# A change to a kernel

A Trainium2 kernel in raw Bass. Each change is traced through the code before it is run; then its result is given, and at the end why.

## The inputs

From the reference program:

~~~python
D_MODEL = 1024
BATCH = 1
SEQ = 1024
DEPTH = 1
CTX_LEN = 256
GRID_W = 64
D_MIX = D_MODEL
MLSTM_HEADS = 4
MLSTM_HEAD_DIM = D_MODEL // 8
D_MLSTM = MLSTM_HEADS * MLSTM_HEAD_DIM
FOURIER_GROUPS = 8
FOURIER_GROUP_DIM = (D_MIX - D_MLSTM) // FOURIER_GROUPS
D_FOURIER = FOURIER_GROUPS * FOURIER_GROUP_DIM
N_DIRS = 2
N_GATE_COLS = N_DIRS * 2 * MLSTM_HEADS
D_IN_PROJ = 4 * D_MLSTM + N_GATE_COLS + D_FOURIER
SPLITS = (2 * D_MLSTM, 3 * D_MLSTM, 4 * D_MLSTM, 4 * D_MLSTM + N_GATE_COLS)
CHUNK = 128
CONV_K = 3
N_EXPERTS = 64
TOP_K = 8
D_EXPERT = D_MODEL // 4
ROUTED_SCALE = 2.5
EXPERT_BLOCK = 128
DEEPNORM_ALPHA = (2.0 * DEPTH) ** 0.25
DEEPNORM_BETA = (8.0 * DEPTH) ** -0.25
LN_EPS = 1e-5
kernel_name = "hybrid_mlstm_fourier_moe_diffusion_block"
_drawn_inputs = setup_inputs
def setup_inputs(seed: int = 0) -> dict:
    key = jax.random.key(seed)
    ks = jax.random.split(key, 24)
    def nrm(k, shape, scale):
        return scale * jax.random.normal(k, shape, jnp.float32)
    f_bias = jnp.linspace(3.0, 6.0, MLSTM_HEADS, dtype=jnp.float32)
    gate_b = jnp.stack([nrm(ks[9], (DEPTH, N_DIRS, MLSTM_HEADS), 0.1),
                        f_bias + nrm(ks[10], (DEPTH, N_DIRS, MLSTM_HEADS), 0.1)], axis=2)
    return {
        "x": nrm(ks[0], (BATCH, SEQ, D_MODEL), 1.0),
        "c": nrm(ks[1], (BATCH, D_MODEL), 1.0),
        "ctx": nrm(ks[2], (BATCH, CTX_LEN, D_MODEL), 1.0),
        "c_ctx": nrm(ks[3], (D_MODEL,), 1.0),
        "w_ada": nrm(ks[4], (DEPTH, D_MODEL, 6 * D_MODEL), 0.5 * D_MODEL ** -0.5),
        "b_ada": nrm(ks[5], (DEPTH, 6 * D_MODEL), 0.02),
        "w_in": nrm(ks[6], (DEPTH, D_MODEL, D_IN_PROJ), D_MODEL ** -0.5),
        "conv_w": nrm(ks[7], (DEPTH, CONV_K, CONV_K, 2 * D_MLSTM), 1.0 / CONV_K),
        "conv_b": nrm(ks[8], (DEPTH, 2 * D_MLSTM), 0.02),
        "gate_b": gate_b,
        "head_g": 1.0 + nrm(ks[11], (DEPTH, D_MLSTM), 0.02),
        "w_out": nrm(ks[12], (DEPTH, D_MIX, D_MODEL), DEEPNORM_BETA * D_MIX ** -0.5),
        "ln1_g": 1.0 + nrm(ks[13], (DEPTH, D_MODEL), 0.02),
        "ln1_b": nrm(ks[14], (DEPTH, D_MODEL), 0.02),
        "w_router": nrm(ks[15], (DEPTH, D_MODEL, N_EXPERTS), D_MODEL ** -0.5),
        "router_bias": nrm(ks[16], (DEPTH, N_EXPERTS), 0.01),
        "w_expert_gu": nrm(ks[17], (DEPTH, N_EXPERTS, D_MODEL, 2 * D_EXPERT), D_MODEL ** -0.5),
        "w_expert_down": nrm(ks[18], (DEPTH, N_EXPERTS, D_EXPERT, D_MODEL), DEEPNORM_BETA * D_EXPERT ** -0.5),
        "w_shared_gu": nrm(ks[19], (DEPTH, D_MODEL, 2 * D_EXPERT), D_MODEL ** -0.5),
        "w_shared_down": nrm(ks[20], (DEPTH, D_EXPERT, D_MODEL), DEEPNORM_BETA * D_EXPERT ** -0.5),
        "ln2_g": 1.0 + nrm(ks[21], (DEPTH, D_MODEL), 0.02),
        "ln2_b": nrm(ks[22], (DEPTH, D_MODEL), 0.02),
    }
def setup_inputs(seed=0):
    import zlib
    import numpy as np
    out = dict(_drawn_inputs(seed))
    spreads = {}
    factors = {'ctx': 7.257,
     'c_ctx': 5.605,
     'conv_b': 8.0,
     'head_g': 33.219,
     'ln2_g': 7.511,
     'ln2_b': 7.771}
    for name, (base, spread) in spreads.items():
        noise = np.random.default_rng([zlib.crc32(name.encode()), seed]).standard_normal(out[name].shape)
        drawn = base * np.exp(spread * noise) if base else spread * noise
        out[name] = __import__('jax').numpy.asarray(drawn.astype(out[name].dtype))
    for name, factor in factors.items():
        out[name] = (out[name] * factor).astype(out[name].dtype)
    return out
~~~

## The kernel

This version passes the check below. Parts that the changes do not touch are left out, as marked.

~~~python
from contextlib import ExitStack
import numpy as np
import concourse.bass as bass
from concourse import mybir
P = 128
D = 1024
KT = D // P
SEQ = 1024
CTX = 256
NTC = CTX // P
NTX = SEQ // P
NT = NTC + NTX
# ... lines 13 to 17 left out
NE = 64
TOPK = 8
DE = 256
XW = D + NE
# ... lines 22 to 28 left out
BIG = 1e30
# ... lines 30 to 37 left out
AX = mybir.AxisListType.X
# ... lines 39 to 42 left out
C_ID, C_REV, C_MF, C_MB, C_ONE, C_LT, C_IOTA, C_SEL = (i * P for i in range(8))
C_HALF = C_SEL + 8 * P
C_TOK = C_HALF + 16
C_P = C_TOK + 64
C_CD = C_P + 7
C_END = C_CD + 256
ARENA = 48192
def constant_tiles():
# ... lines 51 to 54 left out
    c[:, C_MF:C_MF + P] = np.where(p[:, None] <= p[None, :], 0, -BIG)
    c[:, C_MB:C_MB + P] = np.where(p[:, None] >= p[None, :], 0, -BIG)
# ... lines 57 to 62 left out
    c[:, C_TOK:C_TOK + 64] = np.repeat(p[:, None] + P * np.arange(8)[None, :] + 1, TOPK, axis=1)
# ... lines 64 to 82 left out
def build(nc, a, out):
    ctx = ExitStack()
    with ctx:
# ... lines 86 to 92 left out
        cst = sb("cst", C_END)
        A0, B0, C0, D0 = 0, 10240, 19496, 40000
        arena_base = (nc.sbuf_base + 31) // 32 * 32
        arena = sb("arena", ARENA)
        def at(o, n):
            return arena[:, o:o + n]
        ident = cst[:, C_ID:C_ID + P]
        rev = cst[:, C_REV:C_REV + P]
        ones = cst[:, C_ONE:C_ONE + P]
        iota = cst[:, C_IOTA:C_IOTA + P]
# ... lines 103 to 129 left out
        def overlay(name, o, cols, dt):
            return nc.alloc_sbuf_tensor_at(name, [P, cols], dt, offset=arena_base + 4 * o)
# ... lines 132 to 135 left out
        def bank(i):
            return psum[:, 512 * i:512 * i + 512]
        ada = [at(C0, 8192).rearrange("p (k n) -> p k n", k=8), at(C0 + 8192, 8192).rearrange("p (k n) -> p k n", k=8)]
# ... lines 139 to 141 left out
        wsum = [at(C0 + 4096 + 1024 * i, 1024) for i in range(2)]
        mrows = [arena[0:1, C0 + 9216 + 1024 * i:C0 + 10240 + 1024 * i] for i in range(3)] + [arena[0:1, B0 + 8192:B0 + 9216]]
        uT = at(A0, 10240).rearrange("p (k n) -> p k n", k=8)
        wf = at(C0 + 16396, 4096).rearrange("p (k n) -> p k n", k=8)
        fT = at(C0, 4096).rearrange("p (c n) -> p c n", c=4)
        FOLDS = [at(C0 + o, 1025) for o in (6144, 7172, 14600, 16920)]
        half_sum = at(C0 + 15628, 513)
        FOLD_AT = (0, 257, 513, 769)
        G = [at(C0 + o, 2048).rearrange("p (c s n) -> p c s n", c=4, s=4) for o in (4096, 17948)]
        GX = arena[0:1, C0 + 8200:C0 + 8712].rearrange("p (c n) -> p c n", c=4)
        CSW = 2 * NEV + 2 * NOD
        CS = at(C0 + 12288, 2 * CSW).rearrange("p (j n) -> p j n", j=2)
        CSX = arena[0:1, C0 + 12288 + 2 * CSW:C0 + 12288 + 2 * CSW + NEV]
        qtmp = at(C0 + 16400, 2 * 260).rearrange("p (b n) -> p b n", b=2)
# ... lines 156 to 161 left out
        qkT = at(C0, 8192).rearrange("p (c n) -> p c n", c=8)
        kTc = at(C0 + 8192, 1024).rearrange("p (c n) -> p c n", c=4)
        wvog = at(C0 + 9216, 8320).rearrange("p (k n) -> p k n", k=8)
# ... lines 165 to 168 left out
        def row(i):
            return arena[:, (D0, D0 + NR, D0 + 2 * NR, C0 + 17536, C0 + 17536 + NR)[i]:(D0, D0 + NR, D0 + 2 * NR, C0 + 17536, C0 + 17536 + NR)[i] + NR]
# ... lines 171 to 176 left out
        HB = C0 + 9216 + 3 * NR
# ... lines 178 to 182 left out
        hgB = at(C0 + 8192, 512)
        wout = at(C0, 8192).rearrange("p (k n) -> p k n", k=8)
# ... lines 185 to 189 left out
        tT = at(C0 + 8192, 8192).rearrange("p (k n) -> p k n", k=8)
        lnt = at(C0 + 16384, 2 * 1024).rearrange("p (b n) -> p b n", b=2)
        wr = at(C0 + 18432, 512).rearrange("p (k n) -> p k n", k=8)
        rbB = at(C0 + 18432 + 512, 64)
        KB = 2 * WE + 1024
        sc, bs, rp, wt, sl = (at(KB + i * 512, 512) for i in range(5))
        KC = KB + 8 * 512
        m8 = at(KC, 64)
        s8 = at(KC + 64, 64)
        ssum = at(KC + 128, 8)
        cnt, nbf, bend, bbase, zr, n2 = (at(KC + 136 + 64 * i, 64) for i in range(6))
        cnti = arena[:, KC + 520:KC + 584].bitcast(I32)
        p8 = at(KC + 584, 64)
        b8 = at(KC + 648, 64)
        s8i = arena[:, KC + 712:KC + 776].bitcast(I32)
        b8i = arena[:, KC + 776:KC + 840].bitcast(I32)
# ... lines 206 to 217 stand in the diff
        T_WORD, T_X = 0, P + 2
        pairs_rest = sb("pairs_rest", 3, I32, parts=1)
        sgL, hxL, hTL = (at(A0 + 8192 + 512 * i, 512).rearrange("p (b n) -> p b n", b=2) for i in range(3))
        hTL = hTL.rearrange("p b (k n) -> p b k n", k=2)
        wsgu = at(A0 + 2048, 4096).rearrange("p (k n) -> p k n", k=8)
        wsd = at(A0 + 6144, 2048).rearrange("p (k n) -> p k n", k=2)
        wsplit = overlay("split_weights", A0, 4 * WE, F32R)
        xg = at(4 * WE, 2 * XW).rearrange("p (b n) -> p b n", b=2)
        MX = 4 * WE + 2 * XW
        xh = overlay("split_rows", MX, 4 * 1024 + 4 * P, F32R)
# ... lines 228 to 231 left out
        raw = overlay("raw_weights", D0 - WE, 2 * WE, F32)
# ... lines 233 to 237 left out
        zsplit = overlay("split_results", A0, 4 * 1024, F32R)
# ... lines 239 to 245 left out
        hot = overlay("token_onehots", D0 - WE + 10240, 2 * SEQ, F32R)[:, :].rearrange("p (b j n) -> p b j n", b=2, j=NTX)
# ... lines 247 to 255 left out
        def word_of(engine, b):
            return engine.value_load(cols(tbl, b, 1), min_val=0, max_val=NE * P - 1)
# ... lines 258 to 265 left out
        MASK_READY, WT_READY, SLOTS_READY, EB_READY, IDX_READY = range(1, 6)
# ... lines 267 to 286 left out
        S = sem
        @block.sync
        def _(sp):
            sp.dma_start(ccol[:, :], a["cc"]).then_inc(S("c_in"), 16)
            for m in range(2):
                sp.dma_start(rows01[m], a["b_ada"][0:1, m * D:(m + 1) * D].to_broadcast([2, D])).then_inc(S("b_in"), 16)
# ... lines 293 to 300 left out
            sp.dma_start(cst[:, :], a["const"]).then_inc(S("const_in"), 16)
# ... lines 302 to 339 left out
            def load_job(x):
# ... lines 341 to 344 left out
                sp.dma_start(bcast[x % 3].rearrange("p v h n -> p (v h n)"), job_rows[d, s:s + 1, :].to_broadcast([P, 2 * DM])).then_inc(S(f"job_in{x % 3}"), 16)
# ... lines 346 to 348 left out
            sp.dma_start(hgB, a["head_g"].to_broadcast([P, DM])).then_inc(S("hg_in"), 16)
# ... lines 350 to 358 left out
            sp.dma_start(g1B, grow[0:1, :].to_broadcast([P, D])).then_inc(S("rows1_in"), 16)
            sp.dma_start(lg1, a["ln1_g"].to_broadcast([P, D])).then_inc(S("rows1_in"), 16)
            sp.dma_start(lb1, a["ln1_b"].to_broadcast([P, D])).then_inc(S("rows1_in"), 16)
            sp.wait_ge(S("mix_ready"), NTX)
            sp.dma_start(sh2B, grow[1:2, :].to_broadcast([P, D])).then_inc(S("rows1_in"), 16)
            sp.dma_start(sc2B, grow[2:3, :].to_broadcast([P, D])).then_inc(S("rows1_in"), 16)
# ... lines 365 to 368 left out
            for j in range(NTX):
# ... lines 370 to 372 left out
                if j == 4:
                    sp.wait_ge(S("mixt_done"), NTX)
                    sp.dma_start(wr, drows(a["w_router"], 0, NE)).then_inc(S("ws_in"), 16)
                    sp.dma_start(rbB, a["router_bias"].to_broadcast([P, NE])).then_inc(S("ws_in"), 16)
                    sp.dma_start(wsgu, drows(a["w_shared_gu"], 0, 2 * DE)).then_inc(S("ws_in"), 16)
                if j == 6:
                    sp.dma_start(wsd, a["w_shared_down"].rearrange("(p k) n -> p k n", k=2)).then_inc(S("ws_in"), 16)
# ... lines 380 to 385 left out
            def expert_of(o):
                return sp.value_load(cols(tbl, o + T_X, 1), min_val=0, max_val=NE - 1)
# ... lines 388 to 394 left out
            sp.wait_ge(S("route_step"), WT_READY)
            sp.dma_start(t_dram[0:SEQ, D:XW].rearrange("(t p) n -> p t n", p=P), wt.rearrange("p (t n) -> p t n", t=8)).then_inc(S("pad_out"), 16)
            for j in range(NTX):
# ... lines 398 to 402 left out
                if j == 6:
                    sp.wait_ge(S("sgu_done"), NTX)
# ... lines 405 to 411 left out
            pairs_of = sp.value_load(pairs_rest[0:1, 1:2], min_val=TOPK // NBUF, max_val=NE // NBUF)
# ... lines 413 to 428 left out
            filled_of = sp.value_load(pairs_rest[0:1, 2:3], min_val=TOPK, max_val=NE)
            sp.wait_ge(S("lo_split"), filled_of * 6)
            sp.dma_start(g2B, grow[3:4, :].to_broadcast([P, D])).then_inc(S("g2_in"), 16)
# ... lines 432 to 435 left out
            sp.dma_start(lg2, a["ln2_g"].to_broadcast([P, D])).then_inc(S("rows2_in"), 16)
            sp.dma_start(lb2, a["ln2_b"].to_broadcast([P, D])).then_inc(S("rows2_in"), 16)
            rest_of = sp.value_load(pairs_rest[0:1, 0:1], min_val=NE // 2 - 1, max_val=MAXB // 2 - 1)
# ... lines 439 to 450 left out
        def _(pool):
            def rstd_of(var_ready, v, col, done):
# ... lines 453 to 456 left out
                pool.tensor_tensor(rstd[:, col:col + 1], veps[:, col:col + 1], cst[:, C_HALF:C_HALF + 1], ALU.pow).then_inc(S(done), 1)
# ... lines 458 to 477 left out
            def head_rstd(g):
                b = slice(2 * g, 2 * g + 2)
                pool.wait_ge(S("hmv_ready"), 2 * g + 2)
                for op in (lambda: pool.tensor_scalar(hveps[:, b], hmv[:, b, :, 1], EPS, None, ALU.add),
                           lambda: pool.tensor_tensor(hrstd[:, b], hveps[:, b], cst[:, C_HALF:C_HALF + 8].rearrange("p (b h) -> p b h", b=2), ALU.pow),
# ... lines 483 to 487 left out
            def log_decay(x):
# ... lines 489 to 493 left out
                mask = cst[:, (C_MB if d else C_MF):(C_MB if d else C_MF) + P].unsqueeze(1).to_broadcast([P, 4, P])
                pool.tensor_tensor(logd[:, x % 2], rm[:, :, ::-1] if d else rm, mask, ALU.add).then_inc(S("logd_ready"), 1)
            for q, (s, d, t) in enumerate(JOBS):
# ... lines 497 to 501 left out
                pool.tensor_tensor(vw[:, q % 2], V[:, t], COL[:, c0:c0 + 4].unsqueeze(2).to_broadcast([P, 4, VW]), ALU.mult).then_inc(S("vw_ready"), 1)
# ... lines 503 to 505 left out
                    pool.wait_ge(S("hg_in"), 16)
                    pool.tensor_scalar(o, o, 1.0, 0.5, ALU.add, ALU.mult).then_inc(S("pool_step"), 1)
                    n["p"] += 1
                    pool.wait_ge(S("pool_step"), n["p"])
                    pool.tensor_tensor(o, o, hgB, ALU.mult).then_inc(S("og_ready"), 1)
            for g in range(NTX // 2):
                head_rstd(g)
            for j in range(NTX):
                rstd_of((S("y_mv"), j + 1), mvj[:, j % 2, 1:2], j % 2, "y_rstd")
                rstd_of((S("x1_mv"), j + 1), mvk[:, j % 2, 1:2], 2 + j % 2, "x1_rstd")
            pool.wait_ge(S("proj_done"), NTX)
# ... lines 517 to 527 stand in the diff
            pool.wait_ge(S("pad_out"), 16)
            def gather(col, p, nth):
                pool.tensor_copy(idxg[:, p:p + 1], idxT[:, col]).then_inc(S("idx_copied"), 1)
                pool.wait_ge(S("idx_copied"), nth)
                pool.sem_inc(S("passed"), 1)
                pool.indirect_dma_start(out=xg[:, p], out_offset=None, in_=t_dram[:, :],
                                        in_offset=bass.IndirectOffsetOnAxis(ap=idxg[:, p:p + 1], axis=0),
                                        bounds_check=SEQ - 1, oob_is_err=False).then_inc(S(f"gathered{p}"), 16)
            def add_rows(b, p, nth, before):
                pool.wait_ge(S("m_y"), b + 2)
# ... lines 538 to 550 left out
            rest = pool.value_load(pairs_rest[0:1, 0:1], min_val=NE // 2 - 1, max_val=MAXB // 2 - 1)
# ... lines 552 to 563 left out
            for j in range(NTX):
# ... lines 565 to 568 left out
                pool.tensor_tensor(rstd[:, j:j + 1], veps[:, j:j + 1], cst[:, C_HALF:C_HALF + 1], ALU.pow).then_inc(S("y_rstd"), 1)
        @block.scalar
        def _(act):
# ... lines 572 to 584 left out
            for i in range(8):
# ... lines 586 to 588 left out
                if i == 6:
                    act.wait_ge(S("front_dve"), MROW_READY_0 + 3)
                    act.dma_start(grow[0:3, :].rearrange("r n -> (r n)").unsqueeze(0), arena[0:1, C0 + 9216:C0 + 12288]).then_inc(S("mrow_out"), 16)
# ... lines 592 to 687 left out
            def shared_silu(j):
                act.wait_ge(S("sgu_done"), j + 1)
                act.activation(sgL[:, j % 2], bank(3 + j % 2)[:, 0:DE], ACT.Silu).then_inc(S("s_sg"), 1)
# ... lines 691 to 693 left out
            def shared_y(j):
                act.wait_ge(S("sdown_done"), j + 1)
                if j >= 2:
                    act.wait_ge(S(f"acc_out{j % 2}"), 16 * (j // 2))
                copy(yB[:, j % 2], psY).then_inc(S("sy_act"), 1)
            def shared_out(j):
                shared_hT(j)
                shared_y(j)
            def w_high(par, chunks):
                for c in chunks:
                    copy(cols(wsplit, (1 - par) * (2 * WE) + 1024 * c, 1024), cols(raw, (1 - par) * WE + 1024 * c, 1024)).then_inc(S("hi_split"), 1)
# ... lines 705 to 717 stand in the diff
            act.wait_ge(S("pad_out"), 16)
            act.wait_ge(S("gu_ready"), 1)
            w_high(0, range(2))
            shared_hT(NTX - 1)
            w_high(0, range(2, 4))
            act.wait_ge(S("dn_ready"), 1)
            w_high(0, range(4, 6))
            shared_y(NTX - 1)
            def x_high(b, p):
                act.wait_ge(S("m_xt"), b + 1)
# ... lines 728 to 773 left out
            rest = act.value_load(pairs_rest[0:1, 0:1], min_val=NE // 2 - 1, max_val=MAXB // 2 - 1)
# ... lines 775 to 793 left out
        def _(pe):
            mm = pe.matmul
            pe.wait_ge(S("sil_ready"), 1)
            for m in range(2):
                for kc in range(8):
                    if kc % 4 == 0:
                        pe.wait_ge(S(f"ada_in{2 * m + kc // 4}"), 16)
                    for h in range(2):
                        ins = mm(bank(4 + 2 * m + h)[0:2, :], silc[:, 2 * kc:2 * kc + 2], ada[m][:, kc, 512 * h:512 * h + 512], start=(kc == 0), stop=(kc == 7))
                ins.then_inc(S("ada_mm"), 1)
            def modulation_columns():
                pe.wait_ge(S("front_dve"), 2)
                for v in range(2):
                    for k in range(8):
                        o = 16 * v + 2 * k
                        ins = pe.transpose(bank(4)[:, o:o + 2], rows01[v][:, k::8], cst[0:2, C_ID:C_ID + 2])
# ... lines 810 to 826 left out
            for i in range(8):
# ... lines 828 to 830 left out
                for k in range(8):
                    ins = mm(bank(4 + i % 2), wf[:, k, P * c:P * c + P], uT[:, k, CTX + 512 * h:CTX + 512 * h + 512], start=(k == 0), stop=(k == 7))
                ins.then_inc(S("front_mm"), 1)
                if i in SUM_BEHIND:
# ... lines 835 to 838 left out
                    for h2 in range(2):
                        ins = mm(bank(ROWBANKS[g][h2])[0:1, :], ones[:, 0:1], wsum[g % 2][:, 512 * h2:512 * h2 + 512], start=True, stop=True)
                    ins.then_inc(S("ada_mm"), 1)
            pe.wait_ge(S("front_dve"), MROW_READY_0 + 3)
            for c in range(4):
                pe.wait_ge(S("folded"), c + 1)
                for j in range(2):
                    if c >= 2:
                        pe.wait_ge(S("ab_dve") if j else S("ab_act"), c - 1)
                    for g in range(4):
                        o = FOLD_AT[g] + P * j
                        ins = mm(bank(2 * (c % 2) + j)[:, P * g:P * g + P], FOLDS[c][:, o:o + P], cst[:, C_CD + P * (g % 2):C_CD + P * (g % 2) + P], start=True, stop=True)
                    ins.then_inc(S("front_mm"), 1)
            pe.wait_ge(S("front_evac"), 8)
            for c in range(4):
                ins = mm(bank(4)[0:1, P * c:P * c + P], FOLDS[c][:, 2 * P:2 * P + 1], cst[:, C_CD:C_CD + P], start=True, stop=True)
# ... lines 855 to 858 left out
            for c in range(4):
# ... lines 860 to 864 left out
                for g in range(4):
# ... lines 866 to 869 left out
                    for j in range(2):
                        ins = mm(y, G[j][:, c, g], CS[:, j, o:o + w], start=(j == 0), stop=(j == 1 and g > 0))
                    if g == 0:
                        ins = mm(y, GX[:, c], CSX, start=False, stop=True)
# ... lines 874 to 876 left out
            for q, (c, part) in enumerate(QKJOBS):
# ... lines 878 to 880 left out
                for k in range(8):
                    ins = mm(bank(q % 4)[:, 0:n], wqk[:, k, P * c:P * c + P], uT[:, k, o:o + n], start=(k == 0), stop=(k == 7))
                ins.then_inc(S("front_mm"), 1)
            pe.wait_ge(S("wvog_in"), 16)
            def values(t):
                if t >= 2:
                    pe.wait_ge(S("v_evac"), t - 1)
                for k in range(8):
                    ins = mm(bank(4 + t % 2), uT[:, k, P * t:P * t + P], wvog[:, k, 0:512], start=(k == 0), stop=(k == 7))
# ... lines 890 to 894 left out
            for r, (o0, o1, w) in enumerate(GATEPARTS):
                for k in range(8):
                    ins = mm(bank(r)[0:GP, 0:w], wgate[:, k], uT[:, k, o0:o0 + w], start=(k == 0), stop=(k == 7))
                ins.then_inc(S("g_done"), 1)
            def row_columns():
                pe.wait_ge(S("rows_exp"), 2)
                pe.wait_ge(S("front_dve"), COLA_READY)
                for s in range(NT):
                    ins = pe.transpose(bank(2 + s // 5)[:, GP * (s % 5):GP * (s % 5) + GP], colsA[:, P * s:P * s + P], cst[0:GP, C_ID:C_ID + GP])
                ins.then_inc(S("rows_mm"), 1)
                pe.wait_ge(S("rows_exp"), 4)
                for s in range(NT):
                    ins = pe.transpose(bank(7)[:, RP * s:RP * s + RP], colsB[:, P * s:P * s + P], cst[0:RP, C_ID:C_ID + RP])
                ins.then_inc(S("rows_mm"), 1)
                pe.wait_ge(S("front_dve"), DGL_READY)
                mm(bank(7)[:, RP * NT:RP * NT + NT * 8], cst[0:RP, C_ONE:C_ONE + P], dgl[0:RP, :], start=True, stop=True).then_inc(S("rows_mm"), 1)
            for t in range(NTC, NT):
                values(t)
                if t >= NTC:
                    if t > NTC:
                        pe.wait_ge(S("o_evac"), t - NTC)
                    for k in range(8):
                        ins = mm(bank(6), uT[:, k, P * t:P * t + P], wvog[:, k, 512:1024], start=(k == 0), stop=(k == 7))
# ... lines 918 to 935 left out
            def scores(x):
# ... lines 937 to 940 left out
                for h in range(4):
                    ins = mm(bank(x % 2)[:, P * h:P * h + P], qkT[:, 4 + h, P * c:P * c + P], qkT[:, h, P * c:P * c + P], start=True, stop=True)
                ins.then_inc(S("SD_done"), 1)
            def update(q, half, b):
                s, d, t = JOBS[q]
                for i in range(2):
                    h = 2 * half + i
                    ins = mm(bank(b)[:, 256 * i:256 * i + VW], kM[:, t, P * h:P * h + P], vw[:, q % 2, h], start=True, stop=True)
                ins.then_inc(S("U_half"), 1)
                return ins
            for q, (s, d, t) in enumerate(JOBS):
# ... lines 952 to 961 left out
                if x >= 0:
# ... lines 963 to 965 left out
                    for h in range(4):
                        o = psN[:, 512 * (h // 2) + 256 * (h % 2):512 * (h // 2) + 256 * (h % 2) + VW]
                        mm(o, Dt[:, x % 2, P * h:P * h + P], V[:, t, h], start=True, stop=False)
                        ins = mm(o, qI[:, x % 2, P * h:P * h + P], Cst[:, d, h], start=False, stop=True)
                    ins.then_inc(S("N_done"), 1)
            def project(j, ks):
                for h in range(2):
                    o = PROJ[j][:, 512 * h:512 * h + 512]
                    for k in ks:
                        ins = mm(o, mixT[:, k, P * j:P * j + P], wout[:, k, 512 * h:512 * h + 512], start=(k == 4), stop=(k == 3))
# ... lines 976 to 998 left out
            def t_transposes(i):
                pe.wait_ge(S("ln_ready"), i + 1)
                if i >= 1:
                    pe.wait_ge(S("mlp_evac"), TT_EVAC_0 + i)
                else:
                    pe.wait_ge(S("y_read"), 3)
                for k in range(8):
                    ins = pe.transpose(bank(k // 4)[:, P * (k % 4):P * (k % 4) + P], lnt[:, i % 2, k::8], ident)
                ins.then_inc(S("tt_done"), 1)
            for j in range(NTX):
                if j >= 3:
                    pe.wait_ge(S("y_read"), j - 1)
                    project(j, range(4, 8))
                project(j, range(4)).then_inc(S("proj_done"), 1)
                if j == 3:
# ... lines 1014 to 1032 stand in the diff
                pe.wait_ge(S("s_hT"), j + 1)
                if j >= 1:
                    pe.wait_ge(S("sy_act"), j)
                else:
                    pe.wait_ge(S("y_read"), NTX)
# ... lines 1038 to 1091 stand in the diff
                    pe.wait_ge(S("m_xb"), b)
                elif b == 1:
                    pe.wait_ge(S("sy_act"), NTX)
                elif b > 1:
                    pe.wait_ge(S("m_xb"), b)
                for k in range(8):
                    ins = pe.transpose(bank(5 + k // 4 if isinstance(b, int) and b == 1 else k // 4)[:, P * (k % 4):P * (k % 4) + P], xg[:, p, 0:D][:, k::8], ident)
                ins.then_inc(S("m_xt"), 1)
            def part(par, low, o):
                return cols(wsplit, (1 - par) * (2 * WE) + (WE * low + o), 512)
            def gate_up(b, p, par, e):
                pe.wait_ge(S("m_xb"), b + 1)
                for k in range(8):
# ... lines 1105 to 1107 left out
                    mm(bank(3 + p), xk, part(par, 0, 512 * k), start=(k == 0), stop=False)
                    mm(bank(3 + p), xk, part(par, 1, 512 * k), start=False, stop=False)
                    ins = mm(bank(3 + p), xl, part(par, 0, 512 * k), start=False, stop=(k == 7))
# ... lines 1111 to 1116 left out
            def down(b, par, e, first=5):
# ... lines 1118 to 1123 left out
                for h in range(2):
                    for k in range(2):
                        hk, hl = (x[:, P * k:P * k + P] for x in (hTh, hTl))
                        o = 4096 + 1024 * k + 512 * h
                        mm(bank(first + h), hk, part(par, 0, o), start=(k == 0), stop=False)
                        mm(bank(first + h), hk, part(par, 1, o), start=False, stop=False)
                        ins = mm(bank(first + h), hl, part(par, 0, o), start=False, stop=(k == 1))
# ... lines 1131 to 1145 left out
            rest = pe.value_load(pairs_rest[0:1, 0:1], min_val=NE // 2 - 1, max_val=MAXB // 2 - 1)
# ... lines 1147 to 1154 left out
            for j in range(NTX):
# ... lines 1156 to 1159 left out
                if by_pe:
# ... lines 1161 to 1165 left out
                    for h in range(2):
                        mm(y[h], alphaI, x1_in[j][:, 512 * h:512 * h + 512], start=True, stop=False)
                for b in range(2):
                    pe.wait_ge(S("z_split"), b + 1)
                    for h in range(2):
                        mm(y[h], hot[:, b, j], zh[b][:, 512 * h:512 * h + 512], start=(b == 0 and not by_pe), stop=False)
                        mm(y[h], hot[:, b, j], zl[b][:, 512 * h:512 * h + 512], start=False, stop=False)
                pe.wait_ge(S("y_ready"), j + 1)
                for h in range(2):
                    ins = mm(y[h], ident, yres[j][:, 512 * h:512 * h + 512], start=False, stop=True)
                ins.then_inc(S("y_acc"), 1)
        @block.vector
        def _(dve):
            n = {"c": 0}
            def link(ins):
                n["c"] += 1
                ins.then_inc(S("dve_step"), 1)
                dve.wait_ge(S("dve_step"), n["c"])
            tt, ts, stt = dve.tensor_tensor, dve.tensor_scalar, dve.scalar_tensor_tensor
# ... lines 1185 to 1188 left out
            def norm(t):
                dve.wait_ge(S("rstd_ready"), t + 1)
                ts(xin[t], xin[t], mv[:, 2 * t:2 * t + 1], rstd[:, t:t + 1], ALU.subtract, ALU.mult).then_inc(S("xn_ready"), 1)
            def u_evac(g):
                t0, nt = GROUPS[g]
                w = 0 if g else 1
                for k in range(1, 8, 2):
                    dve.wait_ge(S("tr_done"), 8 * g + k + 1)
                    ts(uT[:, k, P * t0:P * (t0 + nt)], bank((8 * g + k) % 4)[:, 0:P * nt], modc[:, 16 + 2 * k + w:17 + 2 * k + w],
                       modc[:, 2 * k + w:2 * k + w + 1], ALU.mult, ALU.add).then_inc(S("uT_dve"), 1)
            def measure(t):
                dve.wait_ge(S(f"x_in{XG[t]}"), 16 * XG.count(XG[t]))
# ... lines 1201 to 1223 left out
            def weigh_rows(i):
# ... lines 1225 to 1231 left out
                for kc in range(4):
                    c = silc[:, 2 * (4 * half + kc):2 * (4 * half + kc) + 1]
                    src = piece[i % 2][:, kc, :]
                    ins = stt(acc, src, c, acc, ALU.mult, ALU.add) if half or kc else ts(acc, src, c, None, ALU.mult)
# ... lines 1236 to 1251 left out
            def fold(c):
                dve.wait_ge(S("front_evac"), 2 * c + 2)
                a_, b_, diff = fT[:, c, 0:512], fT[:, c, 512:1024], fT[:, c, 0:513]
                link(tt(half_sum[:, 0:512], a_, b_, ALU.add))
                link(tt(a_, a_, b_, ALU.subtract))
                link(dve.memset(fT[:, c, 512:513], 0.0))
                tt(FOLDS[c][:, 0:257], half_sum[:, 0:257], half_sum[:, 512:255:-1], ALU.add)
                tt(FOLDS[c][:, 257:513], half_sum[:, 0:256], half_sum[:, 512:256:-1], ALU.subtract)
                tt(FOLDS[c][:, 513:769], diff[:, 0:256], diff[:, 512:256:-1], ALU.subtract)
                tt(FOLDS[c][:, 769:1025], diff[:, 1:257], diff[:, 511:255:-1], ALU.add).then_inc(S("folded"), 1)
# ... lines 1262 to 1274 left out
            for c in range(4):
# ... lines 1276 to 1278 left out
                tt(m[:, 0:513:2], bank(bk)[:, 0:NEV], qtmp[:, 0, 0:NEV], ALU.subtract)
                tt(m[:, 1022:512:-2], bank(bk)[:, 1:NEV - 1], qtmp[:, 0, 1:NEV - 1], ALU.add).then_inc(S("front_dve"), 1)
                dve.wait_ge(S("front_evac"), QTMP_READY_0 + 2 * c + 2)
                tt(m[:, 1:512:2], bank(bk + 2)[:, 0:NOD], qtmp[:, 1, 0:NOD], ALU.subtract)
                tt(m[:, 1023:512:-2], bank(bk + 2)[:, 0:NOD], qtmp[:, 1, 0:NOD], ALU.add).then_inc(S("front_dve"), 1)
            nq = 0
            for c in range(8):
# ... lines 1286 to 1289 left out
                for tap in range(9):
                    src = cbuf[c % 2][:, tap // 3:tap // 3 + 16, tap % 3:tap % 3 + 64]
                    w = convw[:, 9 * c + tap:9 * c + tap + 1]
                    ins = ts(cacc, src, w, None, ALU.mult) if tap == 0 else stt(cacc, src, w, cacc, ALU.mult, ALU.add)
                    if tap < 8 or c >= 4:
                        link(ins)
                if c >= 4:
                    if c >= 5:
                        dve.wait_ge(S("siluc_done"), c - 4)
                    for tap in range(3):
                        src = cbufc[:, tap:tap + 256]
                        w = convw[:, 9 * c + 3 + tap:9 * c + 4 + tap]
                        ins = ts(caccc, src, w, None, ALU.mult) if tap == 0 else stt(caccc, src, w, caccc, ALU.mult, ALU.add)
# ... lines 1303 to 1311 left out
            for r, (o0, o1, w) in enumerate(GATEPARTS):
                dve.wait_ge(S("g_done"), r + 1)
                ts(Ra[0:4, o0:o0 + w], bank(r)[0:4, 0:w], gateb[0:4, 0:1], None, ALU.add)
                ins = ts(Ra[32:36, o1:o1 + w], bank(r)[32:36, 0:w][:, ::-1], gateb[32:36, 0:1], None, ALU.add)
            link(ins)
            dve.wait_ge(S("rl_step"), RF_EVAC)
            ts(Rf, Rf, gateb[0:RP, 1:2], None, ALU.add).then_inc(S("front_dve"), 1)
# ... lines 1319 to 1323 left out
            link(tt(Ra, Ra, Rb, ALU.subtract))
            for s in range(NT):
                sl_ = slice(P * s, P * s + P)
                link(dve.tensor_tensor_scan(Rm[:, sl_], Ra[:, sl_], Ra[:, sl_], mprev[0:RP, s:s + 1], ALU.max, ALU.max))
                link(tt(mprev[0:RP, s + 1:s + 2], Rb[:, P * s + P - 1:P * s + P], Rm[:, P * s + P - 1:P * s + P], ALU.add))
# ... lines 1329 to 1334 left out
            tt(v3(Rw), v3(Ra), v3(Rm)[:, :, P - 1:P].to_broadcast([RP, NT, P]), ALU.subtract).then_inc(S("front_dve"), 1)
            stt(Re, Rb, -1.0, Rm, ALU.mult, ALU.subtract).then_inc(S("front_dve"), 1)
            dve.wait_ge(S("front_dve"), E_READY)
            tt(v3(Ri), mprev[0:RP, 0:NT].unsqueeze(2).to_broadcast([RP, NT, P]), v3(Rm), ALU.subtract).then_inc(S("front_dve"), 1)
            dve.wait_ge(S("front_dve"), I_READY)
            ts(Rm, Rm, -1.0, None, ALU.mult).then_inc(S("front_dve"), 1)
            dve.wait_ge(S("rows_exp"), 5)
            tt(dgl[0:RP, :].rearrange("p (s d x) -> p s d x", s=NT, d=2),
               cst[0:RP, C_ID:C_ID + 64].rearrange("p (d x) -> p d x", d=2)[:, :, 0:4].unsqueeze(1).to_broadcast([RP, NT, 2, 4]),
               v3(Ri)[:, :, P - 1:P].unsqueeze(3).to_broadcast([RP, NT, 2, 4]), ALU.mult).then_inc(S("front_dve"), 1)
# ... lines 1345 to 1372 left out
            def gate(n_):
# ... lines 1374 to 1376 left out
                tt(H[:, j], H[:, j], O[:, j], ALU.mult).then_inc(S("mix_ready"), 1)
            def inter(x):
# ... lines 1379 to 1384 left out
                tt(qI[:, x % 2].rearrange("p (h n) -> p h n", h=4), qkT[:, 0:4, P * c:P * c + P],
                   ri[:, :, ::-1] if d else ri, ALU.mult).then_inc(S("qI_ready"), 1)
            for q, (s, d, t) in enumerate(JOBS):
# ... lines 1388 to 1404 left out
                if x >= 0:
# ... lines 1406 to 1411 left out
                    link(tt(den4, num[:, :, :, DH], den4, ALU.max))
                    link(dve.reciprocal(rec[:, :], den[:, :]))
                    r4 = rec[:, :].rearrange("p (b i) -> p b i", b=2).unsqueeze(3).to_broadcast([P, 2, 2, DH])
                    if s - NTC < 4:
                        ins = tt(H[:, c].rearrange("p (b i n) -> p b i n", b=2, i=2), num[:, :, :, 0:DH], r4, ALU.mult)
# ... lines 1417 to 1434 left out
            def residual(j):
                y = ytmp[:, j % 2]
                dve.wait_ge(S("proj_done"), j + 1)
                tt(y, PROJ[j], g1B, ALU.mult).then_inc(S("y_read"), 1)
# ... lines 1439 to 1457 left out
                stt(lnt[:, j % 2], lnt[:, j % 2], rstd[:, 2 + j % 2:3 + j % 2], sh2B, ALU.mult, ALU.add).then_inc(S("ln_ready"), 1)
            for j in range(NTX):
                residual(j)
                if j >= 1:
                    second_norm(j - 1)
                first_norm(j)
            second_norm(NTX - 1)
            def t3(x):
                return x.rearrange("p (j e) -> p j e", j=8)
            def shared(j):
# ... lines 1468 to 1474 stand in the diff
            link(tt(t3(bs), t3(sc), rbB.unsqueeze(1).to_broadcast([P, 8, NE]), ALU.add))
# ... lines 1476 to 1496 stand in the diff
            link(dve.tensor_copy(nbf, cnti))
            link(ts(nbf[:, 0:1], nbf[:, 0:1], 1.0, None, ALU.max))
            link(dve.tensor_tensor_scan(bend, nbf, zr, 0.0, ALU.add, ALU.add))
# ... lines 1500 to 1506 stand in the diff
            link(ts(s8i, m8, -1.0, None, ALU.add))
            link(ts(b8i, s8i, 7, None, ALU.arith_shift_right))
# ... lines 1509 to 1514 stand in the diff
            link(tt(lastp, lastp, cst[:, C_P:C_P + 1], ALU.min))
            link(ts(n2, bend, lastp, None, ALU.is_le))
            link(dve.tensor_reduce(ebc, n2, AX, ALU.add))
            link(ts(filled, nfill, cst[:, C_P:C_P + 1], None, ALU.is_le))
            link(dve.tensor_reduce(xid, filled, AX, ALU.add))
            ts(xid, xid, float(NE - 1), None, ALU.min).then_inc(S("route_step"), 1)
            rest_, pairs_, experts_ = (pairs_rest[:, i:i + 1] for i in range(3))
            link(ts(rest_, bend[0:1, NE - 1:NE], 1.0, None, ALU.add))
            link(ts(rest_, rest_, 1, None, ALU.arith_shift_right))
            link(ts(rest_, rest_, -1.0, None, ALU.add))
# ... lines 1525 to 1531 stand in the diff
                dve.tensor_copy(tbl[:, T_X:T_X + P], bank(1)[0:1, P:2 * P])
                link(dve.tensor_copy(expert, bank(1)[0:1, 0:P]))
                link(tt(first[:, 1:P], expert[:, 1:P], expert[:, 0:P - 1], ALU.not_equal))
                link(dve.memset(first[:, 0:1], 1.0))
            def table_words():
                link(dve.tensor_tensor_scan(ordinal, first, zrow[0:1, :], 0.0, ALU.add, ALU.add))
                link(ts(more_come, ordinal, nfill[0:1, NE - 1:NE], None, ALU.is_lt))
                link(tt(first, first, more_come, ALU.mult))
                link(stt(first, first, 64.0, ordinal, ALU.mult, ALU.add))
# ... lines 1541 to 1559 stand in the diff
            dve.wait_ge(S("route_step"), IDX_READY)
            dve.sem_inc(S("table_ready"), 1)
            def word(b):
                return word_of(dve, b)
            def x_low(b, p, w):
                dve.wait_ge(S("m_xh"), b + 1)
                dve.tensor_copy(gcol[:, p:p + 1], xg[:, p, D:XW][:, bass.ds((w >> 7) & 63, 1)])
                if isinstance(b, int) and b == 1:
                    tt(xTl[p], psY, xTh[p].bitcast(F32), ALU.subtract).then_inc(S("m_xb"), 1)
                else:
                    tt(xTl[p], psum[:, 0:1024], xTh[p].bitcast(F32), ALU.subtract).then_inc(S("m_xb"), 1)
            def h_low(b):
                dve.wait_ge(S("m_hh"), b + 1)
                tt(hTl, bank(7)[:, 0:2 * P], hTh.bitcast(F32), ALU.subtract).then_inc(S("m_hT"), 1)
            def w_low(e, par, chunks):
                for c in chunks:
                    dve.wait_ge(S("hi_split"), 6 * e + (c + 1))
                    high = cols(wsplit, (1 - par) * (2 * WE) + 1024 * c, 1024).bitcast(F32)
                    tt(cols(wsplit, (1 - par) * (2 * WE) + (WE + 1024 * c), 1024), cols(raw, (1 - par) * WE + 1024 * c, 1024), high,
# ... lines 1579 to 1603 left out
            rest = dve.value_load(pairs_rest[0:1, 0:1], min_val=NE // 2 - 1, max_val=MAXB // 2 - 1)
# ... lines 1605 to 1612 left out
            tt(z_full[0], psY, g2B, ALU.mult).then_inc(S("z_ready"), 1)
            token = den[:, 0:2]
            link(dve.tensor_copy(token, idxT[:, bass.ds(2 * rest, 2)]))
            for b in range(2):
                for j in range(NTX):
                    ins = ts(hot[:, b, j], iota, token[:, b:b + 1], -float(P * j), ALU.subtract, ALU.is_equal)
            link(ins)
            dve.wait_ge(S("block_done"), 2 * rest + 3)
            tt(z_full[1], psum[:, 0:1024], g2B, ALU.mult).then_inc(S("z_ready"), 1)
            link(ts(alphaI, ident, ALPHA, None, ALU.mult))
            def z_low(b):
                dve.wait_ge(S("z_high"), b + 1)
                tt(zl[b], z_full[b], zh[b].bitcast(F32), ALU.subtract).then_inc(S("z_split"), 1)
# ... lines 1626 to 1633 left out
            for j in range(NTX):
                y = yres[j]
                dve.wait_ge(S(f"y_in{j}"), 16)
                if j % 2:
                    tt(y, y, g2B, ALU.mult).then_inc(S("y_ready"), 1)
                else:
                    link(tt(y, y, g2B, ALU.mult))
# ... lines 1641 to 1651 left out
def kernel(**inputs):
# ... lines 1653 to 1660 left out
    arrays = {
# ... lines 1662 to 1678 left out
        "w_gu": flat("w_expert_gu")[0].reshape(NE * P, 8 * 2 * DE),
        "w_dn": flat("w_expert_down")[0].reshape(NE * P, 2 * D),
# ... lines 1681 to 1693 left out
~~~

## The check

Each version is built for the chip and then run in the instruction-level simulator with its race detector on. The run must end, and the outputs must be finite and agree with the reference within bounds. A version can fail by a data race, a semaphore race, a deadlock, NaN or inf, wrong values, a read of memory that it has not written, or a refusal by the build. The simulator fills memory that was never written with NaN and refuses most reads of bytes that still belong to an earlier tile.

## Change 1, to the kernel above

~~~diff
--- before.py
+++ after.py
@@ -206,12 +206,12 @@
         ebc, xid, lastp = (at(KC + 840 + i, 1) for i in range(3))
         filled, nfill = (at(KC + 844 + 64 * i, 64) for i in range(2))
         trows = [arena[0:1, KC + 1024 + P * i:KC + 1024 + P * i + P] for i in range(4)]
-        NOH = 4
-        onehot = overlay("onehot", C0 + 16384, 2 * NOH * P + 2 * P, F32R)
-        oneP = onehot[:, 0:NOH * P].rearrange("p (b n) -> p b n", b=NOH)
-        oneB = onehot[:, NOH * P:2 * NOH * P].rearrange("p (b n) -> p b n", b=NOH)
-        lt_r, ones_r = (onehot[:, (2 * NOH + i) * P:(2 * NOH + i + 1) * P] for i in range(2))
-        mask_r = overlay("mask", C0 + 16384 + 2 * NOH * P + 2 * P, 512, F32R)
+        NOH = 3
+        onehot = overlay("onehot", C0 + 5120, NOH * 2 * TOPK * P, mybir.dt.float16)[:, :].rearrange("p (b v k n) -> p b v k n", b=NOH, v=2, k=TOPK)
+        oneP, oneB = onehot[:, :, 0], onehot[:, :, 1]
+        counting = overlay("counting", C0 + 16384, 2 * P + 512 + NE, F32R)
+        lt_r, ones_r = counting[:, 0:P], counting[:, P:2 * P]
+        mask_r, mask_sum = counting[:, 2 * P:2 * P + 512], counting[:, 2 * P + 512:2 * P + 512 + NE]
         Ttmp = at(C0 + 16384, P)
         idxT = sb("idxT", P + 3, U32)
         tbl = sb("tbl", 2 * P + 2, I32, parts=1)
@@ -517,11 +517,6 @@
             pool.memset(at(4 * WE, 2 * XW), 0.0).then_inc(S("prepared"), 1)
             for i in range(2):
                 pool.dma_start(spare[i:i + 1, :], cst[0:1, 0:D]).then_inc(S(f"added{i}"), 16)
-            pool.wait_ge(S("route_step"), SLOTS_READY)
-            for q in range(64):
-                if q >= NOH:
-                    pool.wait_ge(S("onehot_used"), q - NOH + 1)
-                pool.tensor_scalar(oneP[:, q % NOH], iota, p8[:, q:q + 1], None, ALU.is_equal).then_inc(S("onehotp_ready"), 1)
             pool.wait_ge(S("route_step"), IDX_READY)
             for i in range(2):
                 pool.wait_ge(S(f"t_out{i}"), 64)
@@ -705,13 +700,11 @@
             for j in range(NTX - 2):
                 t_evac(j)
             shared_silu(0)
-            shared_silu(1)
             t_evac(NTX - 2)
             t_evac(NTX - 1)
             act.wait_ge(S("route_mm"), 1)
             act.activation(sc, bank(2), ACT.Sigmoid).then_inc(S("mlp_evac"), 1)
-            shared_out(0)
-            for j in range(2, NTX):
+            for j in range(1, NTX):
                 shared_silu(j)
                 shared_out(j - 1)
             act.wait_ge(S("table_ready"), 1)
@@ -1014,19 +1007,15 @@
                     t_transposes(0)
                 if j >= 3:
                     t_transposes(j - 2)
-            def shared_gu(j, slots=False):
+            def shared_gu(j):
                 pe.wait_ge(S("mlp_evac"), TT_EVAC_0 + j + 1)
                 if j < 2:
                     pe.wait_ge(S("y_read"), NTX - 1)
                 for k in range(8):
                     ins = mm(bank(3 + j % 2), tT[:, k, P * j:P * j + P], wsgu[:, k, :], start=(k == 0), stop=(k == 7))
-                    if k == 7:
-                        ins.then_inc(S("sgu_done"), 1)
-                    if slots:
-                        onehots(2)
-            def shared_down(j, slots=False):
+                ins.then_inc(S("sgu_done"), 1)
+            def shared_down(j):
                 pe.wait_ge(S("s_hx"), j + 1)
-                pe.wait_ge(S("ws_in"), 64)
                 for k in range(2):
                     ins = pe.transpose(bank(7)[:, P * k:P * k + P], hxL[:, j % 2, k::2], ident)
                 ins.then_inc(S("sht_done"), 1)
@@ -1038,54 +1027,48 @@
                 for h in range(2):
                     for k in range(2):
                         ins = mm(bank(5 + h), hTL[:, j % 2, k], wsd[:, k, 512 * h:512 * h + 512], start=(k == 0), stop=(k == 1))
-                        if h == 1 and k == 1:
-                            ins.then_inc(S("sdown_done"), 1)
-                        if slots:
-                            onehots(2)
-            made = [0]
-            def onehots(count):
-                for q in range(made[0], made[0] + count):
-                    pe.wait_ge(S("onehot_ready"), q + 1)
-                    pe.wait_ge(S("onehotp_ready"), q + 1)
-                    mm(bank(2)[:, 0:P], oneP[:, q % NOH], oneB[:, q % NOH], start=(q == 0), stop=(q == 63), skip_group_check=True).then_inc(S("onehot_used"), 1)
-                made[0] += count
-            pe.wait_ge(S("ws_in"), 64)
-            shared_gu(0)
-            shared_gu(1)
-            pe.wait_ge(S("ws_in"), 64)
-            for j in range(NTX):
-                if j == NTX - 2:
-                    t_transposes(NTX - 2)
-                    t_transposes(NTX - 1)
+                ins.then_inc(S("sdown_done"), 1)
+            def route_tile(j):
                 pe.wait_ge(S("mlp_evac"), TT_EVAC_0 + j + 1)
                 for k in range(8):
                     ins = mm(bank(2)[:, NE * j:NE * j + NE], tT[:, k, P * j:P * j + P], wr[:, k, :], start=(k == 0), stop=(k == 7))
-            ins.then_inc(S("route_mm"), 1)
+                return ins
+            def slots_of(j):
+                pe.wait_ge(S("onehot_ready"), j + 1)
+                for k in range(TOPK):
+                    ins = mm(bank(2)[:, 0:P], oneP[:, j % NOH, k], oneB[:, j % NOH, k], start=(j == 0 and k == 0), stop=(j == NTX - 1 and k == TOPK - 1), skip_group_check=True)
+                ins.then_inc(S("onehot_used"), 1)
+            pe.wait_ge(S("ws_in"), 64)
+            for j in range(NTX - 2):
+                route_tile(j)
+            shared_gu(0)
+            t_transposes(NTX - 2)
+            route_tile(NTX - 2)
+            t_transposes(NTX - 1)
+            route_tile(NTX - 1).then_inc(S("route_mm"), 1)
+            shared_gu(1)
             shared_down(0)
+            pe.wait_ge(S("route_step"), MASK_READY)
+            mkv = mask_r.rearrange("p (j e) -> p j e", j=8)
+            below = bank(0).rearrange("p (j e) -> p j e", j=8)
+            mm(below, lt_r, mkv, start=True, stop=True)
+            for i in range(NTX - 1):
+                mm(below[:, i + 1:], ones_r, mkv[:, i].unsqueeze(1).to_broadcast([P, NTX - 1 - i, NE]), start=False, stop=True, skip_group_check=True)
+            pe.wait_ge(S("mask_sum"), 1)
+            mm(bank(1)[:, 0:NE], ones_r, mask_sum, start=True, stop=True).then_inc(S("route_mm"), 1)
             shared_gu(2)
             shared_down(1)
             shared_gu(3)
             shared_down(2)
-            pe.wait_ge(S("route_step"), MASK_READY)
-            mkv = mask_r[:, :].rearrange("p (j e) -> p j e", j=8)
-            for j in range(NTX):
-                for i in range(j + 1):
-                    mm(bank(0)[:, NE * j:NE * j + NE], lt_r if i == j else ones_r, mkv[:, i, :], start=(i == 0), stop=(i == j))
-            for i in range(NTX):
-                ins = mm(bank(1)[:, 0:NE], ones_r, mkv[:, i, :], start=(i == 0), stop=(i == NTX - 1))
-            ins.then_inc(S("route_mm"), 1)
-            shared_gu(4)
-            shared_down(3)
             pe.wait_ge(S("route_step"), EB_READY)
             mm(bank(1)[0:1, 0:P], ebc, ident, start=True, stop=True)
             mm(bank(1)[0:1, P:2 * P], xid, ident, start=True, stop=True).then_inc(S("route_mm"), 1)
-            shared_gu(5, slots=True)
-            shared_down(4, slots=True)
-            shared_gu(6, slots=True)
-            shared_down(5, slots=True)
-            shared_gu(7, slots=True)
-            shared_down(6)
-            shared_down(7)
+            for j in range(4):
+                slots_of(2 * j)
+                slots_of(2 * j + 1)
+                shared_gu(4 + j)
+                shared_down(3 + j)
+            shared_down(NTX - 1)
             def x_transposes(b, p, landed):
                 pe.wait_ge(S(f"gathered{p}"), landed)
                 if not isinstance(b, int):
@@ -1468,7 +1451,6 @@
                 dve.wait_ge(S("s_sg"), j + 1)
                 tt(hxL[:, j % 2], sgL[:, j % 2], bank(3 + j % 2)[:, DE:2 * DE], ALU.mult).then_inc(S("s_hx"), 1)
             shared(0)
-            shared(1)
             dve.wait_ge(S("mlp_evac"), SC_READY_0 + 1)
             dve.wait_ge(S("ws_in"), 64)
             link(dve.memset(zr, 0.0))
@@ -1476,21 +1458,22 @@
             for j in range(8):
                 link(dve.max(m8[:, 8 * j:8 * j + 8], bs[:, NE * j:NE * j + NE]))
                 link(dve.match_replace(rp[:, NE * j:NE * j + NE], m8[:, 8 * j:8 * j + 8], bs[:, NE * j:NE * j + NE], -BIG))
-                if j == 5:
-                    shared(2)
+                if j == 6:
+                    shared(1)
             dve.wait_ge(S("tt_done"), NTX)
             for i in range(2):
                 dve.wait_ge(S(f"t_out{i}"), 64)
             dve.tensor_copy(lt_r, cst[:, C_LT:C_LT + P])
             dve.tensor_copy(ones_r, ones)
-            ts(mask_r[:, :], rp, -BIG, None, ALU.is_equal).then_inc(S("route_step"), 1)
+            ts(mask_r, rp, -BIG, None, ALU.is_equal).then_inc(S("route_step"), 1)
             dve.wait_ge(S("route_step"), MASK_READY)
-            link(tt(wt, sc, mask_r[:, :].bitcast(F32), ALU.mult))
+            link(dve.tensor_reduce(n2, mask_r.bitcast(F32).rearrange("p (j e) -> p e j", j=8), AX, ALU.add))
+            dve.tensor_copy(mask_sum, n2).then_inc(S("mask_sum"), 1)
+            link(tt(wt, sc, mask_r.bitcast(F32), ALU.mult))
             link(dve.tensor_reduce(ssum, t3(wt), AX, ALU.add))
             link(dve.reciprocal(ssum, ssum))
             link(ts(ssum, ssum, ROUTED, None, ALU.mult))
             tt(t3(wt), t3(wt), ssum.unsqueeze(2).to_broadcast([P, 8, NE]), ALU.mult).then_inc(S("route_step"), 1)
-            shared(3)
             dve.wait_ge(S("route_mm"), POS_DONE_0 + 1)
             link(ts(cnti, bank(1)[:, 0:NE], float(P - 1), None, ALU.add))
             link(ts(cnti, cnti, 7, None, ALU.arith_shift_right))
@@ -1500,7 +1483,7 @@
             link(tt(bbase, bend, nbf, ALU.subtract))
             link(ts(bbase, bbase, float(P), 1.0, ALU.mult, ALU.add))
             link(tt(t3(sl), t3(bank(0)), bbase.unsqueeze(1).to_broadcast([P, 8, NE]), ALU.add))
-            link(tt(sl, sl, mask_r[:, :].bitcast(F32), ALU.mult))
+            link(tt(sl, sl, mask_r.bitcast(F32), ALU.mult))
             for j in range(8):
                 ins = dve.max(m8[:, 8 * j:8 * j + 8], sl[:, NE * j:NE * j + NE])
             link(ins)
@@ -1509,6 +1492,8 @@
             link(ts(s8i, s8i, P - 1, None, ALU.bitwise_and))
             link(dve.tensor_copy(b8, b8i))
             dve.tensor_copy(p8, s8i).then_inc(S("route_step"), 1)
+            dve.wait_ge(S("route_step"), SLOTS_READY)
+            shared(2)
             link(ts(filled, nbf, 1.0, None, ALU.min))
             link(dve.tensor_tensor_scan(nfill, filled, zr, 0.0, ALU.add, ALU.add))
             link(ts(lastp, bend[:, NE - 1:NE], -1.0, None, ALU.add))
@@ -1525,7 +1510,6 @@
             link(ts(experts_, nfill[0:1, NE - 1:NE], 0.0, None, ALU.add))
             link(ts(pairs_, nfill[0:1, NE - 1:NE], 1.0, None, ALU.add))
             link(ts(pairs_, pairs_, 1, None, ALU.arith_shift_right))
-            shared(4)
             expert, first, ordinal, more_come = trows
             def table_experts():
                 dve.wait_ge(S("route_mm"), POS_DONE_0 + 2)
@@ -1541,19 +1525,25 @@
                 link(stt(first, expert, 128.0, first, ALU.mult, ALU.add))
                 link(ts(tbl[:, T_WORD:T_WORD + P], first, -1.0, None, ALU.add))
                 link(dve.memset(tbl[:, P:P + 2], 0))
-            for q in range(64):
-                j, k = q // 8, q % 8
-                if q == 24:
+            def onehots(j):
+                if j >= NOH:
+                    dve.wait_ge(S("onehot_used"), j - NOH + 1)
+                tt(oneP[:, j % NOH], iota.unsqueeze(1).to_broadcast([P, TOPK, P]),
+                   p8[:, TOPK * j:TOPK * j + TOPK].unsqueeze(2).to_broadcast([P, TOPK, P]), ALU.is_equal)
+                for k in range(TOPK):
+                    q = TOPK * j + k
+                    ins = ts(oneB[:, j % NOH, k], iota, b8[:, q:q + 1], cst[:, C_TOK + q:C_TOK + q + 1], ALU.is_equal, ALU.mult)
+                ins.then_inc(S("onehot_ready"), 1)
+            for j in range(4):
+                onehots(2 * j)
+                onehots(2 * j + 1)
+                shared(3 + j)
+                if j == 0:
                     table_experts()
-                if q == 32:
+                if j == 1:
                     table_words()
-                if q in (16, 40):
-                    shared(5 if q == 16 else 6)
-                if q >= NOH:
-                    dve.wait_ge(S("onehot_used"), q - NOH + 1)
-                ts(oneB[:, q % NOH], iota, b8[:, q:q + 1], cst[:, C_TOK + q:C_TOK + q + 1], ALU.is_equal, ALU.mult).then_inc(S("onehot_ready"), 1)
-            shared(7)
-            dve.wait_ge(S("onehot_used"), 64)
+            shared(NTX - 1)
+            dve.wait_ge(S("onehot_used"), NTX)
             link(ts(Ttmp, bank(2)[:, 0:P], 0.0, float(SEQ + 1), ALU.is_equal, ALU.mult))
             link(dve.memset(idxT[:, P:P + 3], SEQ))
             stt(idxT[:, 0:P], bank(2)[:, 0:P], -1.0, Ttmp, ALU.add, ALU.add).then_inc(S("route_step"), 1)
~~~

### Trace

1. Hunks in order.
   - Declarations: `onehot` moves to arena word C0+5120, as fp16 with 3 slots. `counting` (lt_r, ones_r, mask_r, mask_sum) sits at C0+16384.
   - Pool: the oneP loop and its waits on SLOTS_READY and `onehot_used` go.
   - Scalar: `shared_silu(1)` moves after the Sigmoid; the loop runs from 1.
   - PE: `route_tile` and `slots_of` are new, the position counts use wide broadcasts on bank 0 and one matmul of `mask_sum` on bank 1, and the shared-expert steps are reordered.
   - Vector: `mask_sum` is made from n2, the shared(j) calls move, and both one-hots are built per token tile (8 increments of `onehot_ready`).

2. Scalar, PE and Vector order: can the new order deadlock? Scalar runs t_evac(0..5), silu(0), t_evac(6), t_evac(7), Sigmoid, silu(1), out(0), silu(2), out(1). PE issues shared_gu(0) before transposes 6 and 7, so silu(0) is served. Then `route_mm` reaches 1, and gu(1) and down(0) follow. down(0) needs `s_hx` 1, from shared(0) at the head of the Vector part. Vector does shared(1) at j == 6, then MASK_READY and `mask_sum`, and PE passes both waits. gu(2) reuses bank 3 after down(0), hence after shared(0) read it. down(2) needs shared(2), which follows SLOTS_READY and needs only gu(2). No cycle here.

3. Slot loop. Vector's onehots(0), (1) and (2) need no wait. onehots(3) waits `onehot_used` 1, which slots_of(0) gives. shared(3) needs gu(3), issued earlier; PE's gu(4) and down(3) follow slots_of(1). The middle trip, onehots(4), waits for 2 and slots_of(1) has given it. The last, onehots(7), waits for 5, from slots_of(4) in trip 2. The final `dve.wait_ge(S("onehot_used"), NTX)` meets 8 increments. Counts agree.

4. New operands. Tokens are at most 1024, which fp16 holds exactly; both matmul operands are fp16 and PSUM gets fp32. In bank 0, `mm(below, lt_r, mkv, start=True...)` covers all 512 columns; the later ones run without start over a subset, so by the Trainium skill's PSUM page they accumulate where the bits are set. Tile j receives lt·m_j plus ones·m_i for i < j, as before. The sum over tiles in mask_sum gives the same total count. Nothing wrong in these sums.

5. `counting`: 256 + 512 + 64 = 832 words at 19496 + 16384 = 35880, up to 36712. It lies inside lnt (2048 words). Vector writes it after `tt_done` NTX and both `t_out` waits, so lnt is dead. Ttmp covers lt_r only after PE has used it. n2 is rewritten later by the same engine, after linked steps. Closed.

6. `onehot` span. 3·2·8·128 = 6144 fp16 = 12288 bytes = 3072 words, from 19496 + 5120 = 24616 to 27688, exactly where tT begins. Does anything else live there? wout (19496 to 27688) is dead once `tt_done` and the last projections are over. WE follows from w_high's six 1024-word chunks: 6144. So `xg = at(4 * WE, 2 * XW)` covers 24576 to 24576 + 2176 = 26752. The one-hots overlap xg in words 24616 to 26752.

7. Who touches xg before the gathers? Pool runs `pool.wait_ge(S("proj_done"), NTX)`, then `pool.memset(at(4 * WE, 2 * XW), 0.0).then_inc(S("prepared"), 1)`. Vector now writes the same bytes through oneP and oneB. Is there an edge from memset to Vector? From second_norm's end to onehots(0), Vector waits on `s_sg`, `mlp_evac`, `ws_in`, `tt_done`, `t_out`, `route_step`, `route_mm` and its own `dve_step`. Their producers are Scalar, PE, SP's DMAs and Vector itself. None of the printed waits is on `prepared`, and the printed PE and Scalar steps of this stretch wait on nothing from Pool. Earlier, Pool's rstd results precede the memset, so they order nothing after it.

8. The removed Pool block matters in a second way. Previously oneP was issued after the memset on Pool, and its `onehotp_ready` fed PE, then `onehot_used`, then Vector. That chain is gone. Pool now goes from the memset to two spare DMAs and `pool.wait_ge(S("route_step"), IDX_READY)`, after Vector has finished its one-hots. So the memset and the one-hot writes are two writers on independent engines with no printed order. Any hidden wait on `prepared` lies in other code; only one in SP's `t_out` path could help, and it is not visible.

9. Even if the memset always lands first, what happens? The gather uses `bounds_check=SEQ - 1, oob_is_err=False`. An empty slot has sum 0, Ttmp 1025 and index 1024 = SEQ, so its row is skipped and keeps what xg held. That was zeros; now it is one-hot bytes. Tiles 6 and 7 lie last in slots 0 and 1. Token 769 in fp16 is 0x6202; in the high half of an fp32 word, 0x62020000 is about 6e20. A few such entries times weights near 0.03 give gate and up near 4e19, whose product, about 1e39, exceeds fp32. Inf may arise, and h_low's subtraction could then give NaN. This comes after the gathers, later than step 7's conflict.

10. Remaining places. The surviving `pe.wait_ge(S("ws_in"), 64)` precedes every use of wr, wsgu and wsd. bank(2) is restarted by slots_of(0) after `onehot_ready` 1, which comes after the Sigmoid read it. xh starts at 26752 and overlaps one-hot slot 2, but its writers follow gathers that need IDX_READY. These close.

11. Weighing. The reorder, counts and arithmetic hold. The fault is the placement of `onehot` over xg: the Pool memset and Vector's one-hot writes share words 24616 to 26752 with no ordering in the printed lines. That conflict is met first, when onehots(0) writes. Behind it stands the destroyed zero fill, which could lead to inf or NaN in padding rows if a hidden wait orders the two writes. The forecast is a data race, with non-finite values as the second candidate.

Verdict before the run: it fails with a data race (chance of passing: 5 in 100).

### Result

The version failed with a data race.

~~~text
RaceCondition: Single-core race (core 0)
WRITE(onehot_49) without proper synchronization with prior op WRITE(arena) which is Pool instruction #134, but this WRITE is only synchronized with Pool instructions through #133.
Prior Instruction I-723 :  PL Memset wait:S[proj_done]>=8 out=[dt.float32@arena_set+24576:[[48192, 128], [1, 2176]]] mode=Const constant=0  update:S[prepared]++1
Current Instruction I-6067 : DVE TensorTensor wait:S[dve_step]>=298 out=[dt.float16@onehot_49_set:[[6144, 128], [1, 1024]]] in=[dt.float32@cst_set+768:[[2263, 128], [0, 8], [1, 128]], dt.float32@arena_set+17992:[[48192, 128], [1, 8], [0, 128]]] op=AluOpType.is_equal 
~~~

## Trying a fix

Steps 6, 7 and 9 found this fault. I-723, Pool instruction #134, is the memset of 2176 words at 24576; I-6067 is the first `oneP` write, with Vector synchronized with Pool only through #133. With `onehot` kept where it is, the repair has to order both writes and leave `xg` zero afterwards. Zeroing after IDX_READY supplies both.

~~~diff
--- before.py
+++ after.py
@@ -515,8 +515,8 @@
                 rstd_of((S("x1_mv"), j + 1), mvk[:, j % 2, 1:2], 2 + j % 2, "x1_rstd")
             pool.wait_ge(S("proj_done"), NTX)
-            pool.memset(at(4 * WE, 2 * XW), 0.0).then_inc(S("prepared"), 1)
             for i in range(2):
                 pool.dma_start(spare[i:i + 1, :], cst[0:1, 0:D]).then_inc(S(f"added{i}"), 16)
             pool.wait_ge(S("route_step"), IDX_READY)
+            pool.memset(at(4 * WE, 2 * XW), 0.0).then_inc(S("prepared"), 1)
             for i in range(2):
                 pool.wait_ge(S(f"t_out{i}"), 64)
~~~

Vector gives IDX_READY after `onehot_used` reaches NTX, so one-hot writes and PE reads precede the memset. Each gather waits on `idx_copied`, from a later Pool instruction, so it follows the zero fill and skipped rows stay zero. `prepared` still gets its one increment, only later. The main risk is a left-out wait on `prepared` in SP that Vector needs before IDX_READY, which would deadlock; the race message makes one behind `t_out` unlikely. A hidden second fault is also possible. Chance of passing: 82 in 100.

The patched version passed the check.

The run confirms that, with the fill behind IDX_READY, the conflict is gone and the values agree; the patched version was not run on a chip. The patch cures the fault: both the order of the writes and the zero fill are restored. It gives up the overlap of the fill with routing, and keeps the new placement of `onehot`. That no left-out step needed `prepared` earlier was a guess, which the run bears out for deadlock. The try's words that skipped rows stay zero hold, by the printed lines, for the first gather into each half of `xg`: a later gather leaves in a skipped row what the half held before it, and whether a left-out line clears it is not shown.

## Why change 1 failed

The rule, from the message, is that two writes to the same bytes by two engines need an ordering edge. Before the change none was needed here: `onehot` lay at `C0 + 16384`, word 35880, outside `xg`. A fill that a later reader relies on must also be the last write to its words before that reader, and must follow the last read of what they held, so an edge from an early memset alone would not have kept the zeros.

The architecture page of the Trainium skill calls unsynchronised access to one memory a real hazard. On a chip a late memset would wipe one-hots; an early one, likelier by timing, leaves one-hot bytes in padding rows, whose effect depends on left-out lines. Harm is unclear (not run).

The trace in hindsight. The forecast was right, by the real cause. Steps 6 and 7 decided it. Recounted, WE = 6144, `counting` (35880 to 36712), the one-hot waits 1, 2 and 5, and 0x6202 for 769 all hold. The result settles step 8's doubt about a hidden wait on `prepared`: for this pair none orders it. Step 8's claim that only a wait in SP's `t_out` path could help was too narrow: Vector also waits on `ws_in`, whose transfers SP issues among left-out lines. Step 9's non-finite padding rows were not seen in a run and rest on assumed weights and left-out lines; the patched version keeps the overlap in words but zeros them after the last one-hot is used, so the rows that the first gather into each half of `xg` skips are zero again.

To carry over. When an overlay moves inside a shared arena, compute its word range against every tensor there, including regions that another engine fills early for later use, and find what orders each pair of accesses to shared words of which at least one is a write. Where a fill must survive, check that it is the last write before its reader.
